# A change to a kernel

A Trainium2 kernel in raw Bass. Each change is traced through the code before it is run; then its result is given, and at the end why.

## The inputs

From the reference program:

~~~python
D_MODEL = 1024
BATCH = 1
SEQ = 256
DEPTH = 2
N_MIXERS = 3
D_FF = 2816
RMS_EPS = 1e-6
S5_WIDTH = D_MODEL
S5_GROUP = 16
S5_GROUPS = S5_WIDTH // S5_GROUP
S5_STATE = 64
S5_CHUNK = 128
S5_DT_MIN = 1e-3
S5_DT_MAX = 1e-1
SB_HEAD_DIM = 64
SB_HEADS = D_MODEL // SB_HEAD_DIM
SB_BLOCK = 128
LRU_WIDTH = D_MODEL
LRU_BLOCK_WIDTH = 256
LRU_BLOCKS = LRU_WIDTH // LRU_BLOCK_WIDTH
LRU_CONV = 4
LRU_C = 8.0
N_S5 = len(range(0, DEPTH, N_MIXERS))
N_SB = len(range(1, DEPTH, N_MIXERS))
N_LRU = len(range(2, DEPTH, N_MIXERS))
kernel_name = "hybrid_s5_stickbreak_rglru_macaron"
~~~

The reference program's inputs, by name, type and shape:

~~~text
x: float32 [1, 256, 1024]
ffn1_norm: float32 [2, 1024]
ffn1_w_in: float32 [2, 1024, 5632]
ffn1_w_out: float32 [2, 2816, 1024]
mix_norm: float32 [2, 1024]
ffn2_norm: float32 [2, 1024]
ffn2_w_in: float32 [2, 1024, 5632]
ffn2_w_out: float32 [2, 2816, 1024]
final_norm: float32 [1024]
s5_w_in: float32 [1, 1024, 1024]
s5_lam_re: float32 [1, 64, 64]
s5_lam_im: float32 [1, 64, 64]
s5_log_dt: float32 [1, 64]
s5_b_re: float32 [1, 64, 64, 16]
s5_b_im: float32 [1, 64, 64, 16]
s5_c_re: float32 [1, 64, 16, 64]
s5_c_im: float32 [1, 64, 16, 64]
s5_d: float32 [1, 1024]
s5_w_out: float32 [1, 1024, 2048]
sb_w_qkv: float32 [1, 1024, 3072]
sb_w_out: float32 [1, 1024, 1024]
lru_w_in: float32 [0, 1024, 2048]
lru_conv_w: float32 [0, 4, 1024]
lru_conv_b: float32 [0, 1024]
lru_w_a: float32 [0, 4, 256, 256]
lru_b_a: float32 [0, 4, 256]
lru_w_x: float32 [0, 4, 256, 256]
lru_b_x: float32 [0, 4, 256]
lru_lambda: float32 [0, 1024]
lru_w_out: float32 [0, 1024, 1024]
~~~

## The kernel

This version passes the check below. Parts that the changes do not touch are left out, as marked.

~~~python
import math
from contextlib import ExitStack
import concourse.bass as bass
from concourse import mybir
F32, F32R, BF16, I32 = mybir.dt.float32, mybir.dt.float32r, mybir.dt.bfloat16, mybir.dt.int32
ALU = mybir.AluOpType
ACT = mybir.ActivationFunctionType
P = 128
SEQ = 256
D = 1024
DF = 2816
KB = D // P
NF = DF // P
EPS = 1e-6
RAW = 3
RING = 4
FFN_UNITS = 3 * NF
S5_IN, S5_OUT = KB, 2 * KB
FFN_BASE = [0, FFN_UNITS + S5_IN + S5_OUT]
S5_BASE = FFN_UNITS
FFN_BASE += [FFN_BASE[1] + FFN_UNITS]
ATT_BASE = FFN_BASE[2] + FFN_UNITS
FFN_BASE += [ATT_BASE + 4 * KB]
UNITS = FFN_BASE[3] + FFN_UNITS
BODY = 4
PREP_TURNS = range(2, NF)
TURNS = (NF - 2) // BODY
WIDE_TURNS = BODY * TURNS - 1
assert (NF - 2) % BODY == 0 and (3 * BODY) % RAW == 0 and (3 * BODY) % RING == 0
STEP_ARRAYS, S5_ARRAYS = 4, 5
GROUP, STATE = 16, 64
PAIRS = 32
CH = 2 * GROUP
STEPS = 4
CHUNKS = SEQ // STEPS
QUARTERS = 4
# ... lines 37 to 43 stand in the diff
assert 2 ** len(ROTATIONS) == CHUNKS
HEAD = 64
NEG = -1e30
# ... lines 47 to 52 left out
def trunk(nc, x_in, gains, wstream, lam_re, lam_im, log_dt, b_re, b_im, c_re, c_im, skip, out):
    with ExitStack() as ctx:
        def sb(name, shape, dt=F32):
            return ctx.enter_context(nc.sbuf_tensor(name, shape, dt))
        def sem(name):
            return ctx.enter_context(nc.semaphore(name))
# ... lines 59 to 63 left out
        g_hi, g_lo = g_both[:, 0], g_both[:, 1]
        h_hi = sb("h_hi", [P, 2, SEQ], F32R)
        h_lo = sb("h_lo", [P, 2, SEQ], F32R)
        tmp = sb("tmp", [P, 2, 4, SEQ])
# ... lines 68 to 74 left out
        par = sb("par", [P, 20, PAIRS])
        par_i = sb("par_i", [P, PAIRS], I32)
        skip_col = sb("skip_col", [P, BLOCKS])
        with nc.sbuf_tensor("low_part", [P, 4096], F32) as low:
            pass
        m_hi = sb("m_hi", [P, KB, SEQ], F32R)
        m_lo = sb("m_lo", [P, KB, SEQ], F32R)
        with nc.sbuf_tensor("s5_memory", [P, 26 * 1024], F32) as arena:
            pass
        state_in = [low[:, :].rearrange("p (a s) -> p a s", a=PAIRS),
                    arena[:, 0:4096].rearrange("p (a s) -> p a s", a=PAIRS)]
        toep = arena[:, 4096:8192].rearrange("p (a s) -> p a s", a=PAIRS)
        state_out = arena[:, 8192:16384].rearrange("p (r a s) -> p r a s", r=2, a=PAIRS)
        b_pow = arena[:, 16384:24576].rearrange("p (r a s) -> p r a s", r=2, a=PAIRS)
        c_zero = arena[:, 24576:26624].rearrange("p (r a s) -> p r a s", r=2, a=PAIRS)
        b_raw = arena[:, 0:1024].rearrange("p (r a h) -> p r a h", r=2, a=PAIRS)
        c_raw = arena[:, 1024:2048].rearrange("p (r a h) -> p r a h", r=2, a=PAIRS)
        dense = [arena[:, 4096 + 2048 * k:6144 + 2048 * k].rearrange("p (a j h) -> p a j h", a=PAIRS, j=STEPS)
                 for k in range(2)]
        powers = arena[:, 2048:2560].rearrange("p (w j r a) -> p w j r a", w=2, j=STEPS, r=2)
# ... lines 95 to 101 stand in the diff
        own_u = arena[:, 25600:26624].rearrange("p (k t n) -> p k t n", k=2, t=2)
        mod = tmp[:, :, :, :].rearrange("p a b t -> p (a b t)").rearrange("p (k n) -> p k n", k=4)
        v = sb("v", [P, 2, D])
# ... lines 105 to 114 left out
        big = sb("big", [P, P])
        r_col = sb("r_col", [P, 2])
        ident_b = sb("ident_b", [P, P], BF16)
# ... lines 118 to 123 stand in the diff
        raw_in = [sem(f"raw_in{s}") for s in range(RAW)]
        hi_ready, lo_ready, unit_done = sem("hi_ready"), sem("lo_ready"), sem("unit_done")
        x_loaded = [sem(f"x_loaded{h}") for h in range(KB // 2)]
        first_half = [sem(f"first_half{unit}") for unit in range(2)]
        half_hi, half_lo, ones_ready = sem("half_hi"), sem("half_lo"), sem("ones_ready")
        gain_loaded, s5_loaded, steps_loaded = sem("gain_loaded"), sem("s5_loaded"), sem("steps_loaded")
        x_ready, ghi_ready, g_ready = sem("x_ready"), sem("ghi_ready"), sem("g_ready")
        sq_ready, sq_added = sem("sq_ready"), sem("sq_added")
        sum_ready, rstd_ready = sem("sum_ready"), sem("rstd_ready")
        root_ready = sem("root_ready")
        acc_ready = sem("acc_ready")
        gu_scaled, silu_ready, h_ready = sem("gu_scaled"), sem("silu_ready"), sem("h_ready")
        low_copied, gu_summed = sem("low_copied"), sem("gu_summed")
        hhi_ready, hlo_ready = sem("hhi_ready"), sem("hlo_ready")
        const_ready, eps_ready = sem("const_ready"), sem("eps_ready")
        par_ready, par_act, par_dve = sem("par_ready"), sem("par_act"), sem("par_dve")
        powers_ready, dense_ready, padded = sem("powers_ready"), sem("dense_ready"), sem("padded")
        turned, turned_read, kernels_done = sem("turned"), sem("turned_read"), sem("kernels_done")
        toep_act, toep_dve = sem("toep_act"), sem("toep_dve")
        rot_started, rot_ready = sem("rot_started"), sem("rot_ready")
        u_copied, u_moved, turned_back = sem("u_copied"), sem("u_moved"), sem("turned_back")
        rotated, unrotated, state_cleared = sem("rotated"), sem("unrotated"), sem("state_cleared")
        zeroed, skip_ready, own_done = sem("zeroed"), sem("skip_ready"), sem("own_done")
        u_ready, inflow_done, inflow_read = sem("u_ready"), sem("inflow_done"), sem("inflow_read")
        v_scanned, state_ready = sem("v_scanned"), sem("state_ready")
        y_done, z_ready, z_turned = sem("y_done"), sem("z_ready"), sem("z_turned")
        m_hi_ready, m_ready = sem("m_hi_ready"), sem("m_ready")
        sg_ready, mix_read = sem("sg_ready"), sem("mix_read")
        rcol_done, rcol_ready, v_ready = sem("rcol_done"), sem("rcol_ready"), sem("v_ready")
        att_const, qk_ready, logits_done = sem("att_const"), sem("qk_ready"), sem("logits_done")
        az_ready, ez_ready, ln_ready = sem("az_ready"), sem("ez_ready"), sem("ln_ready")
        sp_ready, arg_done = sem("sp_ready"), sem("arg_done")
        wts_ready, o_done = sem("wts_ready"), sem("o_done")
        dve_step, pool_step = sem("dve_step"), sem("pool_step")
        xg_ready, y_ready, stored = sem("xg_ready"), sem("y_ready"), sem("stored")
# ... lines 159 to 161 left out
        def turned_z(q):
            return acc[:, q, :].rearrange("p (j t c) -> p t c j", j=STEPS, t=2)
        def two_squares(p):
            return tmp[:, p % 2, 0:2, :].rearrange("p k t -> p (k t)")
# ... lines 166 to 170 left out
            return (state_in[k // 8][:, 4 * (k % 8):4 * (k % 8) + 4, :],
                    mx[:, k % 2, :].rearrange("p (a s) -> p a s", a=4))
        def out_bank(cb):
# ... lines 174 to 179 stand in the diff
        def slot(ring, unit):
            return unit % ring
        @block.sync
        def _(sp):
            def load(unit, s, turn):
                if turn is not None:
                    sp.wait_ge(lo_ready, turn)
# ... lines 187 to 190 left out
            for h in range(2):
                half = slice(D // 2 * h, D // 2 * (h + 1))
# ... lines 193 to 212 left out
            for h in range(KB // 2):
                sp.wait_ge(y_ready, h + 1)
                sp.dma_start(out[:, 2 * h:2 * h + 2, :], g_out[:, 2 * h:2 * h + 2, :]).then_inc(stored, 16)
            sp.wait_ge(stored, 16 * (KB // 2))
        @block.scalar
        def _(act):
            def split_hi(unit, s_raw, s_ring, known=None):
                act.wait_ge(raw_in[s_raw], 16 * (known if known is not None else unit // RAW + 1))
                if not isinstance(unit, int) or unit >= RING:
                    act.wait_ge(unit_done, unit - RING + 1)
                act.activation(w_hi[:, s_ring, :], raw[:, s_raw, :], ACT.Copy).then_inc(hi_ready, 1)
            def split_after(done):
                if done + RING < UNITS:
                    n = done + RING
                    split_hi(n, n % RAW, n % RING)
            def silu(n, f):
                act.wait_ge(gu_scaled, NF * n + f + 1)
# ... lines 230 to 236 stand in the diff
                    act.wait_ge(eps_ready, 1)
                else:
                    act.wait_ge(rstd_ready, n)
                act.activation(rstd[:, :], mx[:, 1, 0:SEQ], ACT.Sqrt, scale=1.0 / D,
                               bias=eps[:, :]).then_inc(root_ready, 1)
            def root_by_steps(n):
                act.wait_ge(sum_ready, n + 1)
                for j in range(STEPS):
                    rows = slice(CH * j, CH * (j + 1))
# ... lines 246 to 249 left out
            def ffn_first(n, norm_index):
                root(norm_index)
                split_after(FFN_BASE[n])
                silu(n, 0)
                round_h(n, 0)
                split_after(FFN_BASE[n] + 1)
            def ffn_second(n):
                g = gate_unit(FFN_BASE[n], 1)
                split_after(g)
                silu(n, 1)
# ... lines 260 to 291 stand in the diff
                ffn_turn(n, last)
            def scaled_block(n, d):
                if n == 0:
                    act.wait_ge(x_loaded[d // 2], 16)
                    act.wait_ge(gain_loaded, 16)
                else:
                    act.wait_ge(x_ready, KB * (n - 1) + d + 1)
                act.activation(g_hi[:, d, :], x[:, d, :], ACT.Copy,
                               scale=gain[:, n, d:d + 1]).then_inc(ghi_ready, 1)
            def squared_pair(n, p):
                two = x[:, 2 * p:2 * p + 2, :].rearrange("p k t -> p (k t)")
                if p == 0:
                    if n:
                        act.wait_ge(sum_ready, n)
                    dst = ssq[:, :]
                else:
                    if p == 3:
                        act.wait_ge(sq_added, 3 * n + 1)
                    dst = two_squares(p)
                act.activation(dst, two, ACT.Square).then_inc(sq_ready, 1)
# ... lines 312 to 315 left out
            def norm(n):
                for d in range(KB):
                    norm_block(n, d)
# ... lines 319 to 322 left out
            def s5_angles():
                pr = lambda k: par[:, k, :]
# ... lines 325 to 327 left out
            def read_turned(k):
                act.wait_ge(turned, k + 1)
                act.activation(*turned_state(k), ACT.Copy).then_inc(turned_read, 1)
            def read_kernels(half):
                act.wait_ge(zeroed, 1)
                act.wait_ge(kernels_done, half + 1)
                for a in range(2):
                    for j in range(STEPS):
                        last = act.activation(*toep_block(half, a, j), ACT.Copy)
                last.then_inc(toep_act, 1)
# ... lines 338 to 343 stand in the diff
                if 8 <= late < 16:
                    read_turned(late)
                if KERNEL_TURN < f <= KERNEL_TURN + 2:
                    read_kernels(f - KERNEL_TURN - 1)
                silu(0, f)
                split_after(g0 + 1)
                round_h(0, f)
                if 0 <= early < 8:
                    read_turned(early + 1)
                if 8 <= late < 16:
                    read_turned(late + 1)
                split_after(g0 + 2)
            def s5_mixer():
                b = S5_BASE
                def inputs(q):
                    act.wait_ge(unit_done, b + 2 * q + 2)
                    if q == 0:
                        act.wait_ge(rot_ready, 1)
                    if q >= 2:
                        act.wait_ge(u_moved, q - 1)
                    act.activation(own_u[:, q % 2].rearrange("p t (j c) -> p t c j", j=STEPS),
                                   acc[:, q, :].rearrange("p (t c j) -> p t c j", t=2, j=STEPS),
                                   ACT.Copy).then_inc(u_copied, 1)
# ... lines 367 to 383 left out
                def round_z(q):
                    act.wait_ge(z_turned, q + 1)
                    act.activation(m_hi[:, 2 * q:2 * q + 2, :].rearrange("p t (c j) -> p t c j", j=STEPS),
                                   turned_z(q), ACT.Copy).then_inc(m_hi_ready, 2)
# ... lines 388 to 395 left out
                for cb in range(KB):
# ... lines 397 to 399 left out
                    act.wait_ge(unit_done, b + KB + 2 * cb + 2)
# ... lines 401 to 404 left out
            def attention():
# ... lines 406 to 442 left out
                for cb in range(KB):
# ... lines 444 to 453 left out
                    act.activation(m_hi[:, cb, :], acc[:, cb % 2, 0:SEQ], ACT.Copy).then_inc(m_hi_ready, 1)
# ... lines 455 to 464 left out
            for h in range(2):
                half = slice(D // 2 * h, D // 2 * (h + 1))
                for unit in range(2):
                    act.wait_ge(raw_in[unit] if h else first_half[unit], 16)
                    act.activation(w_hi[:, unit, half], raw[:, unit, half],
                                   ACT.Copy).then_inc(hi_ready if h else half_hi, 1)
                    pair = 2 * h + unit
                    scaled_block(0, 2 * pair)
                    scaled_block(0, 2 * pair + 1)
                    if pair:
                        squared_pair(0, pair - 1)
            split_hi(2, 2, 2)
            act.wait_ge(steps_loaded, 16 * STEP_ARRAYS)
            act.activation(par[:, 3, :], par[:, 2, :], ACT.Exp).then_inc(par_act, 1)
            squared_pair(0, 3)
# ... lines 480 to 482 left out
            s5_angles()
            ffn_second(0)
# ... lines 485 to 494 stand in the diff
                ffn_first(n, (2, 3, 5)[n - 1])
                ffn_second(n)
# ... lines 497 to 502 stand in the diff
            last_squares()
            root(6)
        @block.vector
        def _(dve):
            count = [0]
            def step(ins):
                count[0] += 1
                ins.then_inc(dve_step, 1)
                dve.wait_ge(dve_step, count[0])
            def split_lo(n):
                dve.wait_ge(hi_ready, n + 1)
                dve.tensor_tensor(w_lo[:, n % RING, :], raw[:, n % RAW, :], w_hi[:, n % RING, :].bitcast(F32),
                                  ALU.subtract).then_inc(lo_ready, 1)
            def split_after(done):
                if done + RING < UNITS:
                    split_lo(done + RING)
            def scale_gu(m, wait_units):
                dve.wait_ge(unit_done, wait_units)
                dve.tensor_tensor(tmp[:, m, 0:2, :], gu[:, m, :].rearrange("p (r t) -> p r t", r=2),
                                  rstd[:, :].unsqueeze(1).broadcast_to([P, 2, SEQ]), ALU.mult).then_inc(gu_scaled, 1)
            def hidden_high(m, n_f):
# ... lines 524 to 537 stand in the diff
                split_after(FFN_BASE[n])
                hidden(0, NF * n + 1)
                split_after(FFN_BASE[n] + 1)
            def ffn_second(n):
                g = gate_unit(FFN_BASE[n], 1)
                split_after(g)
                scale_gu(1, g + 2)
                hidden(1, NF * n + 2)
                split_after(g + 1)
            def sum_gu(m, n_wide, n_f):
                dve.wait_ge(low_copied, n_wide)
                dve.tensor_tensor(tmp[:, m, 0:2, :], (mx, gu)[m][:, :, 0:SEQ], tmp[:, m, 2:4, :],
                                  ALU.add).then_inc(gu_summed, 1)
                dve.wait_ge(gu_summed, n_wide)
                dve.tensor_tensor(tmp[:, m, 0:2, :], tmp[:, m, 0:2, :],
                                  rstd[:, :].unsqueeze(1).broadcast_to([P, 2, SEQ]), ALU.mult).then_inc(gu_scaled, 1)
            def ffn_turn(n, i):
                base = FFN_BASE[n]
                for m in range(BODY):
# ... lines 557 to 566 stand in the diff
                            dve.wait_ge(hi_ready, 3 * BODY * i + (n0 + 1))
                            dve.tensor_tensor(w_lo[:, n0 % RING, :], raw[:, n0 % RAW, :],
                                              w_hi[:, n0 % RING, :].bitcast(F32),
                                              ALU.subtract).then_inc(lo_ready, 1)
                        if k == 1 and not last_turn(m, i):
                            hidden(m % 2, f1)
            def ffn_loop(n, first, last):
                with dve.Fori(first, last) as i:
# ... lines 575 to 580 left out
            def low_part(n, d):
                dve.wait_ge(ghi_ready, KB * n + d + 1)
                dve.scalar_tensor_tensor(g_lo[:, d, :], x[:, d, :], gain[:, n, d:d + 1], g_hi[:, d, :].bitcast(F32),
                                         ALU.mult, ALU.subtract).then_inc(g_ready, 1)
            def ffn_update(n, bank):
                if bank < 3:
                    dve.wait_ge(acc_ready, 3 * n + bank + 1)
                else:
                    dve.wait_ge(unit_done, FFN_BASE[n] + FFN_UNITS)
                two = x[:, 2 * bank:2 * bank + 2, :].rearrange("p k t -> p (k t)")
                dve.scalar_tensor_tensor(two, acc[:, bank, :], 0.5, two, ALU.mult, ALU.add).then_inc(x_ready, 2)
            def norm(n, layer):
                for bank in range(5):
                    if bank < 4:
                        ffn_update(layer, bank)
                    if bank:
                        dve.wait_ge(x_ready, KB * (n - 1) + 2 * bank)
                        low_part(n, 2 * bank - 2)
                        low_part(n, 2 * bank - 1)
            def s5_product(k):
# ... lines 601 to 615 left out
                else:
                    dve.tensor_tensor(mine, mine, other, (ALU.subtract, ALU.add)[(r + w) % 2]).then_inc(dense_ready, 1)
            def s5_rotation(k, r):
# ... lines 619 to 621 left out
                l_re, l_im = (par[:, i, :].unsqueeze(2).broadcast_to([P, PAIRS, n]) for i in ROTATIONS[k])
# ... lines 623 to 628 left out
                step(dve.tensor_tensor(rot[:, r, :, n:2 * n], t[0], t[1], (ALU.subtract, ALU.add)[r]))
# ... lines 630 to 633 left out
                    for j in range(STEPS):
                        last = dve.tensor_copy(*toep_block(half, a, j))
                last.then_inc(toep_dve, 1)
# ... lines 637 to 642 stand in the diff
                scale_gu(f % 2, g0 + 2)
                if KERNEL_TURN < f <= KERNEL_TURN + 2:
                    read_kernels(f - KERNEL_TURN - 1)
                if 0 <= f - FIRST_ROTATED < 4:
                    if f == FIRST_ROTATED:
                        dve.wait_ge(rot_started, 1)
                    s5_rotation(SMALL_ROTATIONS + (f - FIRST_ROTATED) // 2, (f - FIRST_ROTATED) % 2)
                    if f == FIRST_ROTATED + 3:
# ... lines 651 to 657 stand in the diff
                    if p > 1:
                        dve.wait_ge(sq_added, 3 * n + p - 1)
                    dve.tensor_tensor(ssq[:, :], ssq[:, :], two_squares(p), ALU.add).then_inc(sq_added, 1)
# ... lines 661 to 664 left out
            def s5_scale_u(q):
                dve.wait_ge(u_moved, q + 1)
                dve.tensor_tensor(u[:, QP * q:QP * (q + 1), :], acc[:, q, :].rearrange("p (a c) -> p a c", a=QP),
                                  rstd_step[:, :].unsqueeze(1).broadcast_to([P, QP, CHUNKS]),
# ... lines 669 to 672 left out
            def s5_scan(q):
                dve.wait_ge(inflow_done, q + 1)
                if q:
                    dve.wait_ge(state_ready, q)
                else:
                    dve.wait_ge(hlo_ready, NF)
                    dve.wait_ge(state_cleared, 1)
                flow = (gu, mx)[q % 2]
                both, cos, sin = tables(q)
                decay = rho[:, QP * q:QP * (q + 1), :].rearrange("p a c -> p (a c)")
                dve.tensor_tensor(mod[:, 0:2, :], flow[:, :, :], both, ALU.mult).then_inc(rotated, 1)
                dve.tensor_tensor(mod[:, 2, :], flow[:, 0, :], sin, ALU.mult)
                dve.tensor_tensor(mod[:, 3, :], flow[:, 1, :], cos, ALU.mult).then_inc(inflow_read, 1)
# ... lines 686 to 688 left out
                dve.tensor_tensor(mod[:, 3, :], mod[:, 3, :], mod[:, 2, :], ALU.subtract).then_inc(turned_back, 1)
# ... lines 690 to 693 left out
            def s5_state(q):
                both, cos, sin = tables(q)
                real = u[:, QP * q:QP * (q + 1), :]
                each = lambda k: mod[:, k, :].rearrange("p (a c) -> p a c", a=QP)[:, :, 0:CHUNKS - 1]
# ... lines 698 to 708 left out
                dve.tensor_tensor(state_im[:, q % 2, :, 1:CHUNKS], each(1), each(2), ALU.add).then_inc(state_ready, 1)
            def s5_low(q):
                dve.wait_ge(m_hi_ready, 2 * q + 2)
                m = (t[:, 2 * q:2 * q + 2, :].rearrange("p t (c j) -> p t c j", j=STEPS) for t in (m_lo, m_hi))
                lo, hi = m
# ... lines 714 to 716 left out
            def s5_mixer():
# ... lines 718 to 743 left out
                for cb in range(KB):
# ... lines 745 to 751 left out
                    dve.tensor_tensor(x[:, cb, :], x[:, cb, :], tmp[:, cb % 2, 3, :], ALU.add).then_inc(x_ready, 1)
# ... lines 753 to 756 left out
            def attention():
# ... lines 758 to 765 left out
                def scale_qk(cb):
                    dve.wait_ge(unit_done, b + KB + 2 * cb + 2)
# ... lines 768 to 771 left out
                def softplus(cb):
# ... lines 773 to 777 left out
                    dve.tensor_tensor(sp_lo[:, :, :], sp_[:, :, :], sp_hi[:, :, :].bitcast(F32),
                                      ALU.subtract).then_inc(sp_ready, 1)
                def low_o(cb):
                    dve.wait_ge(m_hi_ready, KB + cb + 1)
                    dve.tensor_tensor(m_lo[:, cb, :], acc[:, cb % 2, 0:SEQ], m_hi[:, cb, :].bitcast(F32),
                                      ALU.subtract).then_inc(m_ready, 1)
# ... lines 784 to 801 left out
                for cb in range(KB):
                    dve.wait_ge(unit_done, b + 3 * KB + cb + 1)
# ... lines 804 to 810 left out
            for h in range(2):
                half = slice(D // 2 * h, D // 2 * (h + 1))
                for unit in range(2):
                    dve.wait_ge(hi_ready if h else half_hi, unit + 1)
                    dve.tensor_tensor(w_lo[:, unit, half], raw[:, unit, half], w_hi[:, unit, half].bitcast(F32),
                                      ALU.subtract).then_inc(lo_ready if h else half_lo, 1)
# ... lines 817 to 821 left out
            dve.wait_ge(par_ready, 1)
            dve.reciprocal(par[:, 11, :], par[:, 18, :]).then_inc(par_dve, 1)
            ffn_second(0)
# ... lines 825 to 832 stand in the diff
                ffn_first(n, (2, 3, 5)[n - 1])
                ffn_second(n)
                ffn_loop(n, 0, TURNS - 1)
                if n < 3:
                    norm(n + 2, n)
                split_after(FFN_BASE[n] + FFN_UNITS - 2)
                split_after(FFN_BASE[n] + FFN_UNITS - 1)
                if n == 2:
                    attention()
            for bank in range(4):
                ffn_update(3, bank)
            for d in range(KB):
                dve.wait_ge(x_ready, 5 * KB + d + 1)
                dve.tensor_scalar(g_out[:, d, :], x[:, d, :], gain[:, 6, d:d + 1], None, ALU.mult).then_inc(xg_ready, 1)
# ... lines 847 to 853 left out
        def _(pe):
            def three(dst, unit_slot, cols, hi, lo, start, stop, check=False):
                a, b_ = w_hi[:, unit_slot, cols], w_lo[:, unit_slot, cols]
                pe.matmul(dst, a, hi, start=start, stop=False, skip_group_check=check)
                pe.matmul(dst, a, lo, start=False, stop=False, skip_group_check=check)
                return pe.matmul(dst, b_, hi, start=False, stop=stop, skip_group_check=check)
            def column_unit(dst, s, kbs=range(KB)):
                for kb in kbs:
                    last = three(dst, s, slice(P * kb, P * kb + P), g_hi[:, kb, :], g_lo[:, kb, :],
                                 kb == 0, kb == KB - 1)
                if kbs[-1] == KB - 1:
                    last.then_inc(unit_done, 1)
            def wide_unit(bank, s):
                for kb in range(KB):
                    cols = slice(P * kb, P * kb + P)
                    pe.matmul(bank.rearrange("p (r t) -> p r t", r=2), w_hi[:, s, cols], g_both[:, :, kb, :],
                              start=kb == 0, stop=False, skip_group_check=True)
                    last = pe.matmul(bank[:, 0:SEQ], w_lo[:, s, cols], g_hi[:, kb, :], start=False, stop=kb == KB - 1,
                                     skip_group_check=True)
                last.then_inc(unit_done, 1)
            def two_units(bank, n, ready, first, hi, lo, kbs=range(KB)):
                for kb in kbs:
                    if kb == 0:
                        pe.wait_ge(lo_ready, n + 2)
                    pe.wait_ge(ready, first + kb + 1)
                    for r in range(2):
                        mm = three(bank[:, SEQ * r:SEQ * (r + 1)], (n + r) % RING, slice(P * kb, P * kb + P),
# ... lines 881 to 892 stand in the diff
                pe.matmul(mx[:, 1, 0:SEQ], ones[:, :], ssq[:, 0:SEQ], start=True, stop=False)
                mm = pe.matmul(mx[:, 1, 0:SEQ], ones[:, :], ssq[:, SEQ:2 * SEQ], start=False, stop=True)
                mm.then_inc(sum_ready, 1)
# ... lines 896 to 904 left out
            def ffn_first(n, norm_index):
                if n:
                    pe.wait_ge(gu_scaled, NF * n)
# ... lines 908 to 914 left out
                else:
                    for pair in range(KB // 2):
                        for r in range(2):
                            pe.wait_ge(lo_ready if pair >= 2 else half_lo, r + 1)
                            for kb in (2 * pair, 2 * pair + 1):
                                pe.wait_ge(g_ready, kb + 1)
                                mm = three(gu[:, 0, SEQ * r:SEQ * (r + 1)], r, slice(P * kb, P * kb + P),
                                           g_hi[:, kb, :], g_lo[:, kb, :], kb == 0 and r == 0, kb == KB - 1,
                                           check=True)
                            if pair == KB // 2 - 1:
                                mm.then_inc(unit_done, 1)
# ... lines 926 to 928 left out
            def ffn_second(n):
                g = gate_unit(FFN_BASE[n], 1)
                if n:
                    pe.wait_ge(gu_scaled, NF * n)
# ... lines 933 to 936 left out
                pe.wait_ge(lo_ready, g + 1)
                column_unit(gu[:, 1, 0:SEQ], g % RING)
                pe.wait_ge(lo_ready, g + 2)
                column_unit(gu[:, 1, SEQ:2 * SEQ], (g + 1) % RING)
                pe.wait_ge(lo_ready, g + 3)
                pe.wait_ge(hlo_ready, NF * n + 1)
                down_unit((g + 2) % RING, 0, first=True)
            def ffn_turn(n, i):
                base = FFN_BASE[n]
                for m in range(BODY):
                    g0 = gate_unit(base, 2 + m)
# ... lines 948 to 970 stand in the diff
                    pe.wait_ge(padded, 2)
                elif k == 8:
# ... lines 973 to 975 left out
                elif k == 9:
# ... lines 977 to 983 left out
                mm.then_inc(turned, 1)
# ... lines 985 to 1003 left out
                mm.then_inc(kernels_done, 1)
            def prep_turn(f):
# ... lines 1006 to 1011 stand in the diff
                    turn(early)
                if 8 <= late < 16:
                    turn(late)
                if f == KERNEL_TURN:
                    kernels(0)
                pe.wait_ge(lo_ready, g0 + 2)
                column_unit(gu[:, f % 2, SEQ:2 * SEQ], (g0 + 1) % RING)
                if 0 <= early < 8:
                    turn(early + 1)
                if 8 <= late < 16:
# ... lines 1022 to 1030 stand in the diff
                    for j in range(STEPS):
                        dst = acc[CH * j:CH * (j + 1), q, :].rearrange("p (t i c) -> p t i c", t=2, i=4)[:, :, i, :]
                        src = own_u[:, q % 2, :, CHUNKS * j:CHUNKS * (j + 1)]
                        mm = pe.matmul(dst, ident[:, CH * i:CH * (i + 1)], src, start=True, stop=True)
                mm.then_inc(u_moved, 1)
            def s5_inflow(q):
# ... lines 1037 to 1039 left out
                bank = (gu, mx)[q % 2]
                for a in range(QP):
                    for r in range(2):
                        for g2 in range(2):
                            half = slice(STATE * g2, STATE * (g2 + 1))
# ... lines 1045 to 1073 left out
            def value_gate(cb, kbs, passes, first=False, last=False):
                n = S5_BASE + KB + 2 * cb
                for kb in kbs:
# ... lines 1077 to 1079 left out
                    if kb == kbs[0]:
                        pe.wait_ge(lo_ready if "lo*hi" in passes else hi_ready, n + 2)
                    for r in range(2):
# ... lines 1083 to 1088 left out
                        if last and kb == kbs[-1]:
                            mm.then_inc(unit_done, 1)
            def s5_mixer():
                b = S5_BASE
                def project(k, kbs=range(KB)):
                    pe.wait_ge(lo_ready, b + k + 1)
# ... lines 1095 to 1122 left out
                early, late = range(4), range(4, KB)
# ... lines 1124 to 1133 left out
                for cb in range(2, KB):
                    n = b + KB + 2 * cb
                    pe.wait_ge(mix_read, cb - 1)
                    for r in range(2):
                        pe.wait_ge(lo_ready, n + r + 1)
                        output_unit(gu[:, cb % 2, SEQ * r:SEQ * (r + 1)], (n + r) % RING)
            def output_unit(dst, s):
# ... lines 1141 to 1143 left out
                mm.then_inc(unit_done, 1)
            def attention():
                b = ATT_BASE
                for kb in range(KB):
                    pe.wait_ge(lo_ready, b + kb + 1)
# ... lines 1149 to 1160 left out
                    mm.then_inc(unit_done, 1)
# ... lines 1162 to 1168 left out
                def project(cb, r):
                    n = b + KB + 2 * cb + r
                    pe.wait_ge(lo_ready, n + 1)
# ... lines 1172 to 1218 left out
                def first_outputs(pair, kbs):
                    n = b + 3 * KB + 2 * pair
                    pe.wait_ge(lo_ready, n + 2)
# ... lines 1222 to 1224 left out
                    for kb in kbs:
                        pe.wait_ge(m_ready, KB + kb + 1)
                        for r in range(2):
                            mm = three(out_bank(2 * pair + r), (n + r) % RING, slice(P * kb, P * kb + P),
                                       m_hi[:, kb, :], m_lo[:, kb, :], kb == 0, kb == KB - 1, check=True)
                            if kb == KB - 1:
                                mm.then_inc(unit_done, 1)
# ... lines 1232 to 1258 left out
                for cb in range(4, KB):
                    n = b + 3 * KB + cb
                    pe.wait_ge(lo_ready, n + 1)
# ... lines 1262 to 1286 left out
        def _(pool):
            count = [0]
            def step(ins):
                count[0] += 1
                ins.then_inc(pool_step, 1)
                pool.wait_ge(pool_step, count[0])
            def norm(n):
                for p in range(1, KB // 2):
                    pool.wait_ge(sq_ready, 4 * n + p + 1)
                    if p > 1:
                        pool.wait_ge(sq_added, 3 * n + p - 1)
                    pool.tensor_tensor(ssq[:, :], ssq[:, :], two_squares(p), ALU.add).then_inc(sq_added, 1)
# ... lines 1299 to 1301 left out
            def s5_rates():
# ... lines 1303 to 1307 left out
                tt(par[:, 18, :], par[:, 18, :], par[:, 19, :], ALU.add).then_inc(par_ready, 1)
# ... lines 1309 to 1383 left out
            def s5_tables():
                pool.wait_ge(kernels_done, 2)
                wide = lambda k, n: par[:, k, :].unsqueeze(2).broadcast_to([P, PAIRS, n])
                step(pool.memset(rot[:, 0, :, 0:1], 1.0))
                step(pool.memset(rot[:, 1, :, 0:1], 0.0))
                for k in range(SMALL_ROTATIONS):
# ... lines 1390 to 1394 left out
                    step(pool.tensor_tensor(t[1], im, l_im, ALU.mult))
                    step(pool.tensor_tensor(rot[:, 0, :, n:2 * n], t[0], t[1], ALU.subtract))
                    step(pool.tensor_tensor(t[0], im, l_re, ALU.mult))
# ... lines 1398 to 1404 stand in the diff
            def attention_masks():
                pool.wait_ge(x_ready, 2 * KB)
                step(pool.memset(neg[:, 1, :], -1.0))
                step(pool.memset(big[:, :], 0.0))
                step(pool.affine_select(out=neg[:, 0, :], in_=neg[:, 1, :], compare_op=ALU.is_ge, fill=0.0, base=0,
# ... lines 1410 to 1433 left out
            pool.wait_ge(rot_ready, 1)
            pool.memset(state_im[:, :, :, 0:1], 0.0).then_inc(state_cleared, 1)
            norm(2)
            attention_masks()
            for n in (3, 4, 5):
                norm(n)
def lay_out(a):
# ... lines 1441 to 1443 left out
    def put(block):
        stream[at[0]] = block
        at[0] += 1
    def columns(w, c):
        put(w[:, P * c:P * (c + 1)].reshape(KB, P, P).transpose(1, 0, 2).reshape(P, D))
    def ffn(w_in, w_out):
# ... lines 1450 to 1458 stand in the diff
    for c in range(KB):
        columns(a["s5_w_out"][0], c)
        columns(a["s5_w_out"][0], KB + c)
# ... lines 1462 to 1464 left out
    for k in range(KB):
        put(qkv[P * k:P * (k + 1), 2 * D:])
# ... lines 1467 to 1507 left out
~~~

## The check

Each version is built for the chip and then run in the instruction-level simulator with its race detector on. The run must end, and the outputs must be finite and agree with the reference within bounds. A version can fail by a data race, a semaphore race, a deadlock, NaN or inf, wrong values, a read of memory that it has not written, or a refusal by the build. The simulator fills memory that was never written with NaN and refuses most reads of bytes that still belong to an earlier tile.

## Change 1, to the kernel above

~~~diff
--- before.py
+++ after.py
@@ -37,7 +37,7 @@
 QP = PAIRS // QUARTERS
 PAIR_ORDER = (0, 4, 1, 5, 2, 6, 3, 7)
 BLOCKS = PAIRS // 4
-FIRST_PRODUCT, FIRST_TURNED, KERNEL_TURN, LATE_TURNED, FIRST_ROTATED = 3, 7, 15, 18, 18
+FIRST_PRODUCT, FIRST_TURNED, KERNEL_TURN, LATE_TURNED, FIRST_ROTATED = 3, 7, 15, 18, 17
 SMALL_ROTATIONS = 4
 WARM_UP = 12
 ROTATIONS = [(0, 1), (2, 3), (4, 5), (6, 7), (8, 9), (10, 11)]
@@ -95,7 +95,6 @@
         pool_par = arena[:, 2560:2816].rearrange("p (k w r a) -> p k w r a", k=2, w=2, r=2)
         skip_diag = ssq[:, 0:BLOCKS * CH].rearrange("p (k c) -> p k c", k=BLOCKS)
         rot = arena[:, 16384:20480].rearrange("p (r a c) -> p r a c", r=2, a=PAIRS)
-        rho = arena[:, 20480:22528].rearrange("p (a c) -> p a c", a=PAIRS)
         u = arena[:, 22528:24576].rearrange("p (a c) -> p a c", a=PAIRS)
         rot_tmp = arena[:, 24576:26624].rearrange("p (r a c) -> p r a c", r=2, a=PAIRS)
         state_im = arena[:, 24576:25600].rearrange("p (k a c) -> p k a c", k=2, a=QP)
@@ -118,6 +117,7 @@
         big_b = sb("big_b", [P, P], BF16)
         squares_out = sb("squares_out", [P, KB, SEQ])
         g_out = sb("g_out", [P, KB, SEQ])
+        rho = g_out[:, :, :].rearrange("p k t -> p (k t)").rearrange("p (a c) -> p a c", a=PAIRS)
         acc = ctx.enter_context(nc.psum_tensor("acc", [P, 4, 512], F32))
         gu = ctx.enter_context(nc.psum_tensor("gu", [P, 2, 512], F32))
         mx = ctx.enter_context(nc.psum_tensor("mx", [P, 2, 512], F32))
@@ -174,6 +174,8 @@
             return (gu, mx)[cb // 2 % 2][:, cb % 2, 0:SEQ]
         def z_banks(cb):
             return acc[:, 2:4, 0:384] if cb % 2 else mx[:, :, 0:384]
+        def h_slot(m):
+            return (h_hi[:, m, :], h_lo[:, m, :]) if m < 2 else (m_hi[:, 0, :], m_lo[:, 0, :])
         def last_turn(m, i):
             return isinstance(i, int) and i == TURNS - 1 and m == BODY - 1
         block = ctx.enter_context(nc.Block())
@@ -230,7 +232,8 @@
                 act.activation(tmp[:, f % 2, 2, :], tmp[:, f % 2, 0, :], ACT.Silu).then_inc(silu_ready, 1)
             def round_h(n, f):
                 act.wait_ge(h_ready, NF * n + f + 1)
-                act.activation(h_hi[:, f % 2, :], tmp[:, f % 2, 3, :], ACT.Copy).then_inc(hhi_ready, 1)
+                act.activation(h_slot(2 if f == NF - 1 else f % 2)[0], tmp[:, f % 2, 3, :],
+                               ACT.Copy).then_inc(hhi_ready, 1)
             def root(n):
                 act.wait_ge(sum_ready, n + 1)
                 if n == 0:
@@ -260,32 +263,35 @@
                 round_h(n, 1)
                 split_after(g + 1)
                 split_after(g + 2)
-            def silu_and_round(m, n_f):
+            def silu_and_round(m, n_f, slot):
                 act.wait_ge(gu_scaled, n_f)
                 act.activation(tmp[:, m, 2, :], tmp[:, m, 0, :], ACT.Silu).then_inc(silu_ready, 1)
                 act.wait_ge(h_ready, n_f)
-                act.activation(h_hi[:, m, :], tmp[:, m, 3, :], ACT.Copy).then_inc(hhi_ready, 1)
+                act.activation(h_slot(slot)[0], tmp[:, m, 3, :], ACT.Copy).then_inc(hhi_ready, 1)
             def ffn_turn(n, i):
                 base = FFN_BASE[n]
                 for m in range(BODY):
                     g0 = gate_unit(base, 2 + m)
                     f0 = NF * n + 2 + m
+                    if last_turn(m, i):
+                        silu_and_round(m % 2, BODY * i + (f0 + 1), 2)
+                        split_after(3 * BODY * i + g0)
+                        split_after(3 * BODY * i + g0 + 1)
+                        continue
                     for k in range(3):
-                        if k == 1 and not last_turn(m, i):
+                        if k == 1:
                             act.wait_ge(unit_done, 3 * BODY * i + (g0 + 2))
                             act.wait_ge(hlo_ready, BODY * i + (f0 - 1))
                             act.activation(tmp[:, m % 2, 2:4, :], (mx, gu)[m % 2][:, :, SEQ:2 * SEQ],
                                            ACT.Copy).then_inc(low_copied, 1)
-                        if k == 1 and last_turn(m, i):
-                            silu_and_round(m % 2, BODY * i + (f0 + 1))
                         n0 = g0 + k + RING
                         if not isinstance(i, int) or n0 + 3 * BODY * i < UNITS:
                             act.wait_ge(raw_in[n0 % RAW], (16 * 3 * BODY // RAW) * i + 16 * (n0 // RAW + 1))
                             act.wait_ge(unit_done, 3 * BODY * i + (g0 + k + 1))
                             act.activation(w_hi[:, n0 % RING, :], raw[:, n0 % RAW, :],
                                            ACT.Copy).then_inc(hi_ready, 1)
-                        if k == 1 and not last_turn(m, i):
-                            silu_and_round(m % 2, BODY * i + (f0 + 1))
+                        if k == 1:
+                            silu_and_round(m % 2, BODY * i + (f0 + 1), m % 2)
             def ffn_loop(n, first, last):
                 with act.Fori(first, last) as i:
                     ffn_turn(n, i)
@@ -338,6 +344,14 @@
             def prep_turn(f):
                 g0 = gate_unit(FFN_BASE[0], f)
                 early, late = 2 * (f - FIRST_TURNED), 8 + 2 * (f - LATE_TURNED)
+                if f == NF - 1:
+                    read_turned(late)
+                    silu(0, f)
+                    round_h(0, f)
+                    split_after(g0)
+                    read_turned(late + 1)
+                    split_after(g0 + 1)
+                    return
                 split_after(g0)
                 if 0 <= early < 8:
                     read_turned(early)
@@ -485,10 +499,8 @@
             for f in PREP_TURNS:
                 prep_turn(f)
             act.preload_act_table(ACT.Sqrt)
-            for d in range(KB):
-                scaled_block(1, d)
-            for p in range(KB // 2):
-                squared_pair(1, p)
+            norm(1)
+            split_after(FFN_BASE[0] + FFN_UNITS - 2)
             split_after(FFN_BASE[0] + FFN_UNITS - 1)
             s5_mixer()
             for n in (1, 2, 3):
@@ -497,6 +509,7 @@
                 ffn_loop(n, 0, TURNS - 1)
                 if n < 3:
                     norm(n + 2)
+                split_after(FFN_BASE[n] + FFN_UNITS - 2)
                 split_after(FFN_BASE[n] + FFN_UNITS - 1)
                 if n == 2:
                     attention()
@@ -524,14 +537,14 @@
                 dve.wait_ge(gu_scaled, n_f)
                 dve.wait_ge(silu_ready, n_f)
                 dve.tensor_tensor(tmp[:, m, 3, :], tmp[:, m, 2, :], tmp[:, m, 1, :], ALU.mult).then_inc(h_ready, 1)
-            def hidden_low(m, n_f):
+            def hidden_low(m, n_f, slot):
+                hi, lo = h_slot(slot)
                 dve.wait_ge(h_ready, n_f)
                 dve.wait_ge(hhi_ready, n_f)
-                dve.tensor_tensor(h_lo[:, m, :], tmp[:, m, 3, :], h_hi[:, m, :].bitcast(F32),
-                                  ALU.subtract).then_inc(hlo_ready, 1)
-            def hidden(m, n_f):
+                dve.tensor_tensor(lo, tmp[:, m, 3, :], hi.bitcast(F32), ALU.subtract).then_inc(hlo_ready, 1)
+            def hidden(m, n_f, slot=None):
                 hidden_high(m, n_f)
-                hidden_low(m, n_f)
+                hidden_low(m, n_f, m if slot is None else slot)
             def ffn_first(n, norm_index):
                 root(norm_index)
                 scale_gu(0, FFN_BASE[n] + 2)
@@ -557,10 +570,10 @@
                     g0 = gate_unit(base, 2 + m)
                     f1 = BODY * i + (NF * n + 2 + m + 1)
                     for k in (-1, 0, 1):
-                        if k == 1 and last_turn(m, i):
-                            scale_gu(m % 2, 3 * BODY * i + (g0 + 2))
-                            hidden(m % 2, f1)
-                        elif k == 1:
+                        if k == 0 and last_turn(m, i):
+                            scale_gu(m % 2, 3 * BODY * i + (g0 + 1))
+                            hidden(m % 2, f1, 2)
+                        elif k == 1 and not last_turn(m, i):
                             sum_gu(m % 2, BODY * i + (WIDE_TURNS * (n - 1) + m + 1), f1)
                         n0 = g0 + k + RING
                         if not isinstance(i, int) or n0 + 3 * BODY * i < UNITS:
@@ -637,6 +650,12 @@
             def prep_turn(f):
                 g0 = gate_unit(FFN_BASE[0], f)
                 split_after(g0 - 1)
+                if f == NF - 1:
+                    scale_gu(f % 2, g0 + 1)
+                    hidden(f % 2, f + 1, 2)
+                    split_after(g0)
+                    split_after(g0 + 1)
+                    return
                 split_after(g0)
                 if 0 <= f - FIRST_PRODUCT < 12:
                     s5_product(f - FIRST_PRODUCT)
@@ -651,7 +670,7 @@
                         dve.sem_inc(rot_ready, 1)
                 hidden_high(f % 2, f + 1)
                 split_after(g0 + 1)
-                hidden_low(f % 2, f + 1)
+                hidden_low(f % 2, f + 1, f % 2)
             def add_squares(n):
                 for p in range(1, KB // 2):
                     dve.wait_ge(sq_ready, 4 * n + p + 1)
@@ -825,8 +844,8 @@
             for f in PREP_TURNS:
                 prep_turn(f)
             norm(1, 0)
+            add_squares(1)
             split_after(FFN_BASE[0] + FFN_UNITS - 2)
-            add_squares(1)
             split_after(FFN_BASE[0] + FFN_UNITS - 1)
             s5_mixer()
             for n in (1, 2, 3):
@@ -881,12 +900,13 @@
                                    hi[:, kb, :], lo[:, kb, :], kb == 0 and r == 0, kb == KB - 1, check=True)
                         if kb == KB - 1:
                             mm.then_inc(unit_done, 1)
-            def down_unit(s, m, first=False, last_block=False):
+            def down_block(d, s, m, first=False, stop=False):
+                hi, lo = h_slot(m)
+                return three(acc[:, d // 2, SEQ * (d % 2):SEQ * (d % 2 + 1)], s, slice(P * d, P * d + P),
+                             hi, lo, first, stop, check=True)
+            def down_unit(s, m, first=False):
                 for d in range(KB):
-                    mm = three(acc[:, d // 2, SEQ * (d % 2):SEQ * (d % 2 + 1)], s, slice(P * d, P * d + P),
-                               h_hi[:, m, :], h_lo[:, m, :], first and d % 2 == 0, last_block, check=True)
-                    if last_block and d % 2 and d < KB - 1:
-                        mm.then_inc(acc_ready, 1)
+                    mm = down_block(d, s, m, first=first and d % 2 == 0)
                 mm.then_inc(unit_done, 1)
             def squares(n):
                 pe.wait_ge(sq_added, 3 * (n + 1))
@@ -948,23 +968,36 @@
                     f0 = NF * n + 2 + m
                     pe.wait_ge(gu_scaled, BODY * i + (f0 - 1))
                     for r in range(2):
-                        pe.wait_ge(lo_ready, 3 * BODY * i + (g0 + r + 1))
                         if last_turn(m, i):
-                            column_unit(gu[:, m % 2, SEQ * r:SEQ * (r + 1)], (g0 + r) % RING)
+                            pe.wait_ge(lo_ready, 3 * BODY * i + (g0 + r))
+                            column_unit(gu[:, m % 2, SEQ * r:SEQ * (r + 1)], (g0 + r - 1) % RING)
                         else:
+                            pe.wait_ge(lo_ready, 3 * BODY * i + (g0 + r + 1))
                             wide_unit((mx, gu)[m % 2][:, r, :], (g0 + r) % RING)
-                    pe.wait_ge(lo_ready, 3 * BODY * i + (g0 + 3))
-                    pe.wait_ge(hlo_ready, BODY * i + f0)
-                    down_unit((g0 + 2) % RING, (m + 1) % 2)
+                    if last_turn(m, i):
+                        pe.wait_ge(lo_ready, 3 * BODY * i + (g0 + 2))
+                        down_unit((g0 + 1) % RING, m % 2)
+                    elif not last_turn(m + 1, i):
+                        pe.wait_ge(lo_ready, 3 * BODY * i + (g0 + 3))
+                        pe.wait_ge(hlo_ready, BODY * i + f0)
+                        down_unit((g0 + 2) % RING, (m + 1) % 2)
             def ffn_loop(n, first, last):
                 with pe.Fori(first, last) as i:
                     ffn_turn(n, i)
                 ffn_turn(n, last)
             def ffn_tail(n):
                 g = gate_unit(FFN_BASE[n], NF - 1)
-                pe.wait_ge(lo_ready, g + 4)
-                pe.wait_ge(hlo_ready, NF * n + NF)
-                down_unit((g + 3) % RING, (NF - 1) % 2, last_block=True)
+                for bank in range(KB // 2):
+                    for k in range(2):
+                        if bank == 0:
+                            pe.wait_ge(lo_ready, g + k + 3)
+                            pe.wait_ge(hlo_ready, NF * n + NF - 1 + k)
+                        for d in (2 * bank, 2 * bank + 1):
+                            mm = down_block(d, (g + 2 + k) % RING, 2 * k, stop=k == 1)
+                        if bank == KB // 2 - 1:
+                            mm.then_inc(unit_done, 1)
+                    if bank < KB // 2 - 1:
+                        mm.then_inc(acc_ready, 1)
             def turn(k):
                 if k == 0:
                     pe.wait_ge(const_ready, 1)
@@ -1006,6 +1039,8 @@
                 g0 = gate_unit(FFN_BASE[0], f)
                 early, late = 2 * (f - FIRST_TURNED), 8 + 2 * (f - LATE_TURNED)
                 pe.wait_ge(gu_scaled, f - 1)
+                if f == NF - 1:
+                    g0 -= 1
                 pe.wait_ge(lo_ready, g0 + 1)
                 column_unit(gu[:, f % 2, 0:SEQ], g0 % RING)
                 if 0 <= early < 8:
@@ -1022,9 +1057,11 @@
                     turn(late + 1)
                 if f == KERNEL_TURN:
                     kernels(1)
+                if f == NF - 2:
+                    return
                 pe.wait_ge(lo_ready, g0 + 3)
-                pe.wait_ge(hlo_ready, f)
-                down_unit((g0 + 2) % RING, (f + 1) % 2)
+                pe.wait_ge(hlo_ready, f - (f == NF - 1))
+                down_unit((g0 + 2) % RING, (f + (f < NF - 1)) % 2)
             def s5_move(q):
                 pe.wait_ge(u_copied, q + 1)
                 for i in range(4):
@@ -1398,7 +1435,6 @@
                     step(pool.tensor_tensor(t[1], re, l_im, ALU.mult))
                     step(pool.tensor_tensor(rot[:, 1, :, n:2 * n], t[0], t[1], ALU.add))
                 pool.sem_inc(rot_started, 1)
-                pool.wait_ge(turned, 16)
                 step(pool.tensor_scalar(rho, par[:, 19, :].unsqueeze(2).broadcast_to([P, PAIRS, CHUNKS]), 1.0, None,
                                         ALU.mult))
                 step(pool.memset(rho[:, :, 0:1], 0.0))
@@ -1450,9 +1486,11 @@
         for f in range(NF):
             columns(w_in, f)
             columns(w_in, NF + f)
-            if f:
-                put(w_out[P * (f - 1):P * f])
-        put(w_out[P * (NF - 1):])
+            if f and f != NF - 2:
+                down = f - 1 - (f == NF - 1)
+                put(w_out[P * down:P * (down + 1)])
+        for down in (NF - 2, NF - 1):
+            put(w_out[P * down:P * (down + 1)])
     ffn(a["ffn1_w_in"][0], a["ffn1_w_out"][0])
     for c in range(KB):
         columns(a["s5_w_in"][0], c)
~~~

### Trace

1. The diff, hunk by hunk.
- `FIRST_ROTATED` goes from 18 to 17.
- `rho` leaves `arena[:, 20480:22528]` and becomes a view of `g_out` (8*256 = 2048 = 32*64 elements).
- New `h_slot(m)`: slots 0 and 1 are `h_hi/h_lo`; slot 2 is `m_hi[:, 0, :]`, `m_lo[:, 0, :]`.
- ACT `round_h`, `silu_and_round`, `ffn_turn`: the last hidden block goes to slot 2; the last turn is reordered.
- ACT `prep_turn(21)`: own branch with `read_turned(14)`, `read_turned(15)`, `split_after(62)`, `split_after(63)`.
- ACT main: `norm(1)` replaces separate loops; one more `split_after` per FFN.
- DVE `hidden_low`, `hidden`, `ffn_turn`, `prep_turn(21)`: slot 2; scaling waits one unit fewer. `add_squares(1)` moves ahead of a split.
- PE: `down_block`, reordered last turns, a tail bank by bank over two down units.
- Pool: `pool.wait_ge(turned, 16)` removed.
- `lay_out`: down 19 moves behind gate/up 21, then downs 20 and 21.

2. Stream order against the consumers. For f from 1 to 20 the gate is at unit 3f-1. f=19: 56, 57, down 18 at 58. f=20: 59, 60, no down. f=21: 61, 62, then `down = 21-1-1` = 19 at 63. Then 64 and 65 hold downs 20 and 21. The total stays 66.
PE `prep_turn(21)`: `g0 -= 1` gives 61, so columns 61 and 62, down at 63 with `hlo_ready >= 20` and slot `(21+0)%2` = 1, where h19 lies. The tail has g = 62: units 64 and 65, slots 0 and 2, `hlo_ready` 21 and 22. Counts and data agree.

3. Is h20's slot 0 free when ACT writes it? `h_ready` 21 follows `scale_gu(0, 61)`, which needs unit 60 done, hence unit 58 (down 18, the last reader of slot 0). The Trainium skill's TensorE page says matmuls complete in program order. Closed.

4. Can the splits of FFN 0 deadlock? ACT at f=20 does splits 63, 64 and 65; the last needs `unit_done >= 62`, unit 61. PE unit 61 needs `lo_ready >= 62` and `gu_scaled >= 20`, both earlier. At f=21 ACT waits for `turned` 15. PE prints `turn(late)` before unit 62 and `turn(late + 1)` after it. DVE scales at `unit_done >= 63` after split 65, whose hi is done. ACT then rounds, splits 66 (`unit_done >= 63`), reads turn 15, and splits 67 (`unit_done >= 64`, down 19). Down 19 needs lo 64 and hlo 20 only. The tail needs lo 66 and hlo 22. No cycle appears.

5. Do units 68 and 69 block? DVE and ACT finish norm 1 before those splits. Norm 1 needs `x_ready`, fed by `acc_ready` and `unit_done >= 66`, all from the tail. Units 66 and 67 are split already. Some PE lines of the mixer are left out, but units 0..65 do not depend on 68. The first square writes `ssq` after `sum_ready >= 1`, long past.

6. `acc_ready`: the tail increments after banks 0, 1, 2 with k=1, three per FFN. Bank 3 carries `unit_done` twice. `ffn_update` waits `3 * n + bank + 1`, else `FFN_BASE[n] + FFN_UNITS`. The counts match.

7. The looped FFNs, last turn: i=4, m=3, base-relative g0=62. PE columns use 61 and 62, and down 19 waits `lo_ready >= 64` without any `hlo_ready` wait. Can h19's low part be missing? `lo_ready` 64 is the split of unit 63, which DVE issues at m=2, k=0. `hidden(1, ...)` for f=19 stands at the end of m=1, k=1, before it on the same queue. The Trainium skill's PSUM page calls VectorE's queue strict FIFO, though that alone does not spell out completion. Between them DVE also runs the m=2, k=-1 split, and the unit 63 split follows that in turn; the wait is indirect but its producer stands two vector operations later. This is a small residual, not a shown failure.
The m=2 turn skips its down by `elif not last_turn(m + 1, i)`; in the Fori `i` is no int, so downs remain. Units per turn agree.

8. `rho` in `g_out`: the printed writers of `g_out` come at the end, after all scans. Pool writes `rho`, then waits `rot_ready`, then clears `state_im` and raises `state_cleared`; `s5_scan(0)` waits for that. The removed `turned` wait guarded the old bytes 20480:22528, inside `b_pow`'s second half. The small rotations write `rot` at 16384:20480, the first half, after `kernels_done >= 2` (turn 15). Turns 8..15 may still read the second half, which the new `rho` no longer touches. Closed.

9. `FIRST_ROTATED` = 17: rotations at f = 17..20, `rot_ready` raised at f=20, before the early return at 21. `rot_started` depends on `kernels_done` 2 from PE turn 15 and no longer on late turns, so waiting at 17 cannot cycle. If 18 had stayed, the fourth rotation would have been skipped; 17 fits.

10. Slot 2: which bytes are these in FFN 0? The lines are `with nc.sbuf_tensor("low_part", [P, 4096], F32) as low: pass`, then `m_hi` and `m_lo`, each 8*256 = 2048 fp32 per partition. `low` is released at once, so the next two allocations take the same 4096 elements. Thus `m_hi[:, 0, :]` is `low[:, 0:256]` and `m_lo[:, 0, :]` is `low[:, 2048:2304]`.

11. What lives in `low` then? `state_in = [low[:, :]..., arena[:, 0:4096]...]`, viewed as 32 pairs of 128. `turned_state(k)` returns `state_in[k // 8][:, 4 * (k % 8):...]`, and `read_turned(k)` copies the transposed values there. For k=0 this is `low[:, 0:512]`, for k=4 `low[:, 2048:2560]`. With `FIRST_TURNED` = 7, k=0..7 run at f = 7..10. Nothing printed writes these bytes afterwards until f=21.

12. At f=21 ACT executes `round_h(0, 21)` with slot 2 and writes `low[:, 0:256]`: pairs 0 and 1 of `state_in[0]`. DVE `hidden(1, 22, 2)` writes `low[:, 2048:2304]`: pairs 16 and 17. Is `state_in[0]` still needed? It is the input-to-state matrix, and `s5_inflow(q)` forms `bank[r]` for the 8 pairs of a quarter. The operand lines are left out, but turns 8..15 of the sibling array only end at f=21, so the inflow must come after; the inflow source `u` comes from the mixer's projections. Pairs 0, 1 fall in quarter 0, pairs 16, 17 in quarter 2. No later `read_turned` restores k=0 or k=4. Before the change `m_hi` was first written by `round_z`, in the mixer.

13. Is it a race instead? ACT's overwrite follows its own turned copies of f=7..10 by many semaphore waits. DVE's write waits `hhi_ready` 22, after those ACT copies. PE's inflow comes after the tail, which waits `hlo_ready >= 22`. All accesses are ordered, and the bytes hold finite values. For FFNs 1 to 3 `state_in` is dead, so slot 2 is harmless there.

14. Weighing. The unit order, semaphore counts and `rho` move hold up; the missing `hlo_ready` wait in step 7 is a minor doubt. The certain fault is the aliasing: the last hidden block of FFN 0 replaces four pairs of the S5 input matrix, so those inflows are computed from FFN activations and the S5 contribution is finite but wrong. The forecast is wrong values.

Verdict before the run: it gives wrong values (chance of passing: 9 in 100).

### Result

The version read memory that it had not written, or went out of bounds.

~~~text
RuntimeError: Attempt to read data for sbuf tensor low_part (id: 24) accessed memory that's potentially conflicting with
  - m_hi (line 56, 
~~~

## Trying a fix

Steps 10 to 12 found this fault: `m_hi` covers live bytes of `low_part`, tensor 24, and the read of that tensor is refused; the message is cut after "line 56,". Slot 2 needs rounded-type bytes idle until the tail ends: block `KB - 1` of `g_hi` and `g_lo`.

~~~diff
--- before.py
+++ after.py
@@ -176,5 +176,5 @@
             return acc[:, 2:4, 0:384] if cb % 2 else mx[:, :, 0:384]
         def h_slot(m):
-            return (h_hi[:, m, :], h_lo[:, m, :]) if m < 2 else (m_hi[:, 0, :], m_lo[:, 0, :])
+            return (h_hi[:, m, :], h_lo[:, m, :]) if m < 2 else (g_hi[:, KB - 1, :], g_lo[:, KB - 1, :])
         def last_turn(m, i):
             return isinstance(i, int) and i == TURNS - 1 and m == BODY - 1
~~~

The last `scale_gu` waits for both column units of block 21, so the old g is read before slot 2 is written. The next norm writes block 7 only after bank 3's `x_ready`, which waits for the whole tail. No count or space total changes. The refused read hid the later mixer, so the `rho` move into `g_out`, whose address rests on left-out lines, remains the main risk; passing is still likelier. Chance of passing: 77 in 100.

The patched version read memory that it had not written, or went out of bounds.

~~~text
RuntimeError: Attempt to read data for sbuf tensor s5_memory (id: 27) accessed memory that's potentially conflicting with
  - g_out (line 56, 
~~~

### A second try, on top of the first

The first fault is gone; another that it hid now shows. A read of `s5_memory`, tensor 27, met bytes that belong to `g_out`; the message is cut after "line 56,". The `arena` is released by `pass` before `g_out` is allocated, so `g_out` can lie on arena bytes. The only printed write of `g_out` before the mixer is Pool's `rho`, which the change moved there. With `rho` 2048 elements wide, it covers arena data still to be read. A repair has to give `rho` bytes dead from its write through the scans. `arena[:, 20480:22528]` holds only the second half of `b_pow` there, whose last reader is turn 15, so a wait of the write for `turned` 16 is enough. The `rho` lines are the fault; `squares_out`, also allocated after the release, is likely no safer.

~~~diff
--- before.py
+++ after.py
@@ -96,4 +96,5 @@
         skip_diag = ssq[:, 0:BLOCKS * CH].rearrange("p (k c) -> p k c", k=BLOCKS)
         rot = arena[:, 16384:20480].rearrange("p (r a c) -> p r a c", r=2, a=PAIRS)
+        rho = arena[:, 20480:22528].rearrange("p (a c) -> p a c", a=PAIRS)
         u = arena[:, 22528:24576].rearrange("p (a c) -> p a c", a=PAIRS)
         rot_tmp = arena[:, 24576:26624].rearrange("p (r a c) -> p r a c", r=2, a=PAIRS)
@@ -118,5 +119,4 @@
         squares_out = sb("squares_out", [P, KB, SEQ])
         g_out = sb("g_out", [P, KB, SEQ])
-        rho = g_out[:, :, :].rearrange("p k t -> p (k t)").rearrange("p (a c) -> p a c", a=PAIRS)
         acc = ctx.enter_context(nc.psum_tensor("acc", [P, 4, 512], F32))
         gu = ctx.enter_context(nc.psum_tensor("gu", [P, 2, 512], F32))
@@ -1436,4 +1436,5 @@
                     step(pool.tensor_tensor(rot[:, 1, :, n:2 * n], t[0], t[1], ALU.add))
                 pool.sem_inc(rot_started, 1)
+                pool.wait_ge(turned, 16)
                 step(pool.tensor_scalar(rho, par[:, 19, :].unsqueeze(2).broadcast_to([P, PAIRS, CHUNKS]), 1.0, None,
                                         ALU.mult))
~~~

The patch gives `rho` the place and the wait of the passing kernel, so its write follows every read of `b_pow`. `rot_started` still precedes the wait, so the rotations from block 17 on do not depend on it, and PE's turn 15 needs nothing that Pool raises afterwards; no cycle appears. The reordered units, bank-wise tail and slot 2 in g stay. Left-out lines of the mixer may still hide a third fault, but passing is likely. Chance of passing: 86 in 100.

The patched version passed the check.

The run confirms the two patches together on the simulator, not on a chip. The last one cures: `rho` and its wait are as in the passing kernel. It gives up Pool's early write of `rho`; slot 2 and the unit order stay. "holds only the second half of `b_pow`" is false: those 2048 elements are the first half of that 4096-element half. "whose last reader is turn 15" guesses at left-out operands, and so does the claim that the write of `rho` then follows every read of `b_pow`. The patch restores the place and the wait together, so the run does not show that the removed wait was at fault while `rho` lay in `g_out`.

## Why change 1 failed

Two names over one range decide both failures. The check refuses most reads of bytes that still belong to another tile, and a tensor freed by `pass` keeps its views while later tensors take its space. Before the change the printed mixer writes of `m_hi` stood in `round_z`, and `rho` was itself a view of `arena`, held back by `pool.wait_ge(turned, 16)`.

For slot 2, `gu_scaled` 22 follows unit 62, the last reader of g in the first FFN, and `norm(1)` rewrites block 7 after `unit_done` 66. By the code a chip is harmed by the first fault too: four pairs of the matrix are lost, and no printed line rebuilds them. That outcome is not run.

The second fault has the same rule. A tensor allocated after `arena` is released is not idle merely because its own name is unused: its address counts. Which part of `arena` the moved `rho` met rests on left-out allocations, so the lost data and the reader are not shown.

The trace in hindsight. Steps 10 to 12 reached the first cause with the right bytes. Step 13 stopped short: "All accesses are ordered, and the bytes hold finite values" leaves out the simulator's rule on ownership, and step 14 wrongly took "wrong values" from it. Both allocations and `h_slot` were printed.

Step 8 missed the second fault. It asked who writes `g_out` by name and checked the bytes that `rho` left, then wrote "Closed" without asking which bytes `rho` now takes. Step 10 applied that very question to `low`; the release of `arena` and the later allocation of `g_out` were printed as well. Step 14's statement that the "`rho` move" holds up falls with it.

The doubt in step 7 names no fault that fired: down 19 waits `lo_ready` 64, and the split of unit 63 follows `hidden` for f = 19 on the DVE queue. The patched version keeps that last turn and passes, which does not settle the chip. Step 9 holds one false clause: it says that `rot_started` "no longer" depends on the late turns, but `pool.sem_inc(rot_started, 1)` already stood before the removed wait, which held back the writes of `rho`. The conclusion that waiting at f = 17 makes no cycle is unaffected.

To carry over. When a change moves a buffer or its first write, list every freed allocation whose address the new place may share. Check that no older data there is still to be read through a view of it, and that no such view is written while the new data is in use. The last use of the new place's own name is not enough. If older data is read through such a view after a write through the other name, forecast the simulator's refusal of the read before wrong values, since the simulator refuses most such reads.
